# A change to a kernel

A Trainium2 kernel in raw Bass. Each change is traced through the code before it is run; then its result is given, and at the end why.

## The inputs

From the reference program:

~~~python
D_MODEL = 1024
BATCH = 1
SEQ = 512
DEPTH = 2
N_MIXERS = 2
N_A_LAYERS = (DEPTH + 1) // 2
N_B_LAYERS = DEPTH // 2
ATT_HEADS = 16
ATT_KV_HEADS = 4
HEAD_DIM = D_MODEL // ATT_HEADS
GROUP = ATT_HEADS // ATT_KV_HEADS
IDX_HEADS = 8
IDX_DIM = 64
TOPK_MAX = 256
Q_BLOCK = 128
ROPE_THETA = 10000.0
Q_COLS = ATT_HEADS * HEAD_DIM
KV_COLS = ATT_KV_HEADS * HEAD_DIM
IQ_COLS = IDX_HEADS * IDX_DIM
IK_COLS = IDX_DIM
IW_COLS = IDX_HEADS
IN_COLS = Q_COLS + 2 * KV_COLS + IQ_COLS + IK_COLS + IW_COLS
RWKV_HEAD = 64
RWKV_HEADS = D_MODEL // RWKV_HEAD
DECAY_LORA = 64
ICL_LORA = 64
GATE_LORA = 160
LNX_EPS = 64e-5
D_FF = 4 * D_MODEL
NORM_EPS = 1e-6
DEPTH_2 = 1
MIX_WIDTH = D_MODEL
CONV_WIDTH = MIX_WIDTH // 2
CONV_GROUPS = 8
CONV_K = 3
MLSTM_HEADS = 4
MLSTM_V_DIM = (MIX_WIDTH - CONV_WIDTH) // MLSTM_HEADS
MLSTM_QK_DIM = MLSTM_V_DIM // 2
CHUNK = 128
D_FF_2 = 2816
FFN_RESIDUAL_SCALE = 0.5
EPS = 1e-6
NEG_INF = -1e30
W_IN_COLS = sum(IN_SIZES)
def setup_inputs(seed=0):
    out = dict(first_inputs(seed))
    for name, value in second_inputs(seed + 1).items():
        if name != "x":
            out[name + "_2"] = value
    return out
def setup_inputs(seed=0):
    import zlib
    import numpy as np
    out = dict(_drawn_inputs(seed))
    spreads = {}
    factors = {'rwkv_w1': 6.418,
     'rwkv_w2': 6.699,
     'rwkv_lnx_w': 4.32,
     'rwkv_lnx_b': 3.651,
     'conv_b_2': 4.972,
     'gate_i_bias_2': 8.0,
     'mlstm_norm_2': 3.249,
     'norm_ffn2_post_2': 3.633}
    for name, (base, spread) in spreads.items():
        noise = np.random.default_rng([zlib.crc32(name.encode()), seed]).standard_normal(out[name].shape)
        drawn = base * np.exp(spread * noise) if base else spread * noise
        out[name] = __import__('jax').numpy.asarray(drawn.astype(out[name].dtype))
    for name, factor in factors.items():
        out[name] = (out[name] * factor).astype(out[name].dtype)
    return out
~~~

## The kernel

This version passes the check below. Parts that the changes do not touch are left out, as marked.

~~~python
import numpy as np
from contextlib import ExitStack
from itertools import chain
import concourse.bass as bass
from concourse import mybir
from concourse.alu_op_type import AluOpType as ALU
F32 = mybir.dt.float32
F32R = mybir.dt.float32r
I32 = mybir.dt.int32
ACT = mybir.ActivationFunctionType
AX = mybir.AxisListType
P = 128
T = 512
D = 1024
KT = D // P
NB = T // P
HD = 64
PIECE = 2048
NEG = -1e30
SCORE_OUT = float(np.float32(-3.0e38))
SCORE_TAKEN = float(np.float32(-3.3e38))
# ... lines 22 to 24 left out
Q_COLS, KV_COLS, IQ_COLS, IK_COLS, IW_COLS = 1024, 256, 512, 64, 8
# ... lines 26 to 38 left out
def constants():
    i = np.arange(P)
    k, m = i[:, None], i[None, :]
    c = {}
    c["ident"] = (k == m)
    c["ones"] = np.ones((P, P))
    c["swap"] = (k == (m // 64) * 64 + (m % 64 + 32) % 64)
    c["blockones"] = (k // 64 == m // 64)
    c["causal_bias"] = np.where(m <= k, 0.0, NEG)
    c["causal_score"] = np.where(m <= k, 0.0, SCORE_OUT)
    c["s_lt_t"] = (k < m)
    c["s_le_t"] = (k <= m)
    c["s_ge_t"] = (k >= m)
    for lv in range(LEVELS):
        b = 1 << lv
        level = (k // (2 * b) == m // (2 * b)) & (k // b % 2 == 1) & (m // b % 2 == 0)
        if lv:
            c[f"level{lv}"] = level[:, np.arange(P) // b % 2 == 0]
# ... lines 57 to 62 stand in the diff
        hr[2 * j, j * P:j * P + 64] = 1
        hr[2 * j + 1, j * P + 64:(j + 1) * P] = 1
    c["head_row"] = hr
    rr = np.zeros((P, 4 * P))
    for h in range(4):
        rr[[h, 32 + h], h * P:(h + 1) * P] = 1
    c["row_pick"] = rr
    c["eps"] = np.concatenate([np.full((P, 1), 1e-6), np.full((P, 1), 64e-5)], 1)
    reset = np.ones((P, T))
    reset[:, ::P] = 0
    c["chunk_start"] = reset
    return {n: np.asarray(a, np.float32) for n, a in c.items()}
def rope_table():
    inv = (1.0 / (np.float32(10000.0) ** (np.arange(0, HD, 2, dtype=np.float32) / np.float32(HD)))).astype(np.float32)
    ang = np.arange(T, dtype=np.float32)[:, None] * inv[None, :]
    cos, sin = np.cos(ang).astype(np.float32).T, np.sin(ang).astype(np.float32).T
# ... lines 79 to 85 stand in the diff
          "mix": ["s_le_t", "s_ge_t", "row_pick"]}
def const_group(g):
    return np.concatenate([_CONST[n] for n in GROUPS[g]], 1)
class Signal:
    def __init__(self, sem, step, told):
        self.sem, self.step, self.n, self.value, self.told = sem, step, 0, {}, told
    def tick(self, *events):
        self.n += self.step
        for e in events:
            assert e not in self.value, e
            self.value[e] = self.n
        return self.sem, self.step
    def at(self, event):
        return self.sem, self.value[event] if event in self.value else self.told[event] if self.told else 1
    def now(self):
        return self.sem, self.n
class Banks:
    def __init__(self, bufs):
        self.bufs, self.turn, self.kept, self.holder, self.free = bufs, -1, set(), {}, {}
    def take(self, use, keep=False):
        self.turn = (self.turn + 1) % 8
        while self.turn in self.kept:
            self.turn = (self.turn + 1) % 8
        if keep:
            self.kept.add(self.turn)
        self.holder[use] = self.turn
        return self.turn
# ... lines 113 to 118 left out
class Signals:
    def __init__(self, new):
# ... lines 121 to 143 left out
        self.vector_step = new("vector_step")
# ... lines 145 to 155 left out
        self.rope_cos = new("rope_cos")
        self.rope_sin = new("rope_sin")
        self.roped = new("roped")
        self.scored = new("scored")
        self.relu = new("score_relu")
        self.score = new("score_added")
        self.top = new("top_found")
        self.bias = new("bias_ready")
# ... lines 164 to 169 stand in the diff
        self.pt_dve = new("prob_t_by_vector")
        self.valued = new("valued")
        self.v_kept = new("v_kept")
        self.u_sq = new("u_squared")
        self.u_hi = new("u_hi_written")
        self.u_lo = new("u_lo_written")
# ... lines 176 to 227 left out
class Kernel:
    def __init__(self, nc, io, told):
# ... lines 230 to 233 left out
        self.bank = Banks([self.ctx.enter_context(nc.psum_tensor(f"bank{i}", [P, T], F32)) for i in range(8)])
# ... lines 235 to 238 left out
        self.stat = self.sb("stat", [P, 6, NB])
# ... lines 240 to 244 left out
        self.scratch = [self.sb(f"scratch{i}", [P, T]) for i in range(6)]
        self.squares = self.scratch[0:4]
# ... lines 247 to 257 left out
    def sb(self, name, shape, dt=F32, ctx=None, **kw):
        return (ctx or self.ctx).enter_context(self.nc.sbuf_tensor(name, shape, dt, **kw))
    def constants(self, group, ctx=None, **kw):
        t = self.sb(f"const_{group}", [P, sum(_CONST[n].shape[1] for n in GROUPS[group])], F32, ctx, **kw)
        at = 0
# ... lines 263 to 267 left out
    def c(self, name, rows=P):
        return self.consts[name][0:rows, :]
# ... lines 270 to 284 left out
def plan_weights(io):
# ... lines 286 to 295 left out
    ki = w_in[:, o3:o3 + 64].rearrange("(k p) n -> p k n", p=P)
# ... lines 297 to 355 left out
        for n, (rows, at, nk, cols, width, src) in enumerate(parts):
# ... lines 357 to 364 left out
def cut_hi(k, until):
    act, s = k.act, k.s
    while k.cut["act"] <= min(until, len(k.pieces) - 1):
# ... lines 368 to 378 left out
        if name == "q":
            for q in range(4):
                r_, h_ = (t[:, 512 * q:512 * q + 512] for t in (raw, k.Wh[w]))
                act.activation(h_.rearrange("p (i u c) -> p u i c", u=2, i=4), r_.rearrange("p (u i c) -> p u i c", u=2, i=4),
                               ACT.Copy).then_inc(*s.w_hi.tick((i, q), *([i] if q == 3 else [])))
        else:
            act.activation(k.Wh[w][:, 0:n], raw[:, 0:n], ACT.Copy).then_inc(*s.w_hi.tick(i))
# ... lines 386 to 413 left out
def take(k, use, signal, event, keep=False):
    b = k.bank.take(use, keep)
    if b in k.bank.free:
        freed_by, freed_at = k.bank.free[b]
        k.pe.wait_ge(*freed_by.at(freed_at))
    k.bank.frees(use, signal, event)
    return k.bank[use]
# ... lines 421 to 488 left out
def operand_scalar(k, stage, j, gain, ready, used=()):
# ... lines 490 to 492 left out
    k.act.activation(k.Hh[:, j, :], k.X[:, j, :], ACT.Copy, scale=gain).then_inc(*k.s.h_hi.tick((stage, j)))
# ... lines 494 to 497 left out
def square_scalar(k, stage, j, src, ready, adder, gained=False):
    act, s = k.act, k.s
    act.wait_ge(*ready[0].at(ready[1]))
    for g in range(2 if gained else 1):
        ssq = (k.ssq_, k.ssq2_)[g]
        scale = k.vec("final_norm", j) if g else 1.0
        if j == 0:
            act.activation(ssq[:, :], src, ACT.Square, scale=scale).then_inc(*s.squared.tick((stage, j, g)))
# ... lines 506 to 509 left out
        act.activation(k.squares[slot][:, :], src, ACT.Square, scale=scale).then_inc(*s.squared.tick((stage, j, g)))
def add_square(k, engine, adder, stage, j, gained=False):
    if j == 0:
        return
    for g in range(2 if gained else 1):
# ... lines 515 to 521 left out
        engine.tensor_tensor(ssq[:, :], ssq[:, :], k.squares[slot][:, :], ALU.add).then_inc(*adder.tick((stage, j, g)))
# ... lines 523 to 532 left out
def root_scalar(k, stage):
    act, s = k.act, k.s
    act.wait_ge(*s.ssq_summed.at(stage))
    act.activation(k.stat[:, 0, :], k.bank[stage, "ssq"][:, 0:NB], ACT.Sqrt, bias=k.c("eps")[:, 0:1],
                   scale=1.0 / D).then_inc(*s.root.tick(stage))
def rstd_vector(k, stage):
    dve, s = k.dve, k.s
    dve.wait_ge(*s.root.at(stage))
    dve.reciprocal(k.stat[:, 0, :], k.stat[:, 0, :]).then_inc(*s.rstd.tick(stage))
# ... lines 542 to 544 left out
    k.dve.tensor_tensor(k.diag[:, :, :], k.c("ident").unsqueeze(1).to_broadcast([P, NB, P]),
                        k.stat[:, row, :].unsqueeze(2).to_broadcast([P, NB, P]),
                        ALU.mult).then_inc(*k.s.diag.tick(stage))
# ... lines 548 to 571 left out
def load_x_tensor(k):
    pe, s = k.pe, k.s
    pe.wait_ge(*s.vecs_loaded.at("all"))
    ident = k.c("ident")
    out = take(k, "vecs", s.vecs, "vecs")
    pe.transpose(out[:, 0:P], k.vecs_in[:, 0, :], ident)
    pe.transpose(out[:, P:VROWS], k.vecs_in[0:VROWS - P, 1, :],
                 ident[0:VROWS - P, 0:VROWS - P]).then_inc(*s.turned.tick("vecs"))
    for j in range(KT):
# ... lines 581 to 583 left out
        for t in range(NB):
            mm = pe.transpose(out[:, t * P:(t + 1) * P], k.xin[:, t, j * P:(j + 1) * P], ident)
# ... lines 586 to 604 left out
def store_tensor(k, x_event):
    pe, s = k.pe, k.s
    for t in range(NB):
        for half in range(2):
            out = take(k, ("x_out", t, half), s.x, ("out", t, half))
            for jj in range(4):
                j = half * 4 + jj
                pe.wait_ge(*s.x.at(x_event(j)))
                mm = pe.transpose(out[:, jj * P:(jj + 1) * P], k.X[:, j, t * P:(t + 1) * P], k.c("ident"))
# ... lines 614 to 623 left out
        k.sp.dma_start(k.io["out"][0][t * P:(t + 1) * P, :], k.xout[:, t, :]).then_inc(*k.s.stored.tick(t))
    k.sp.wait_ge(*k.s.stored.at(NB - 1))
WIDTH = [P * (b + 1) for b in range(NB)]
ROPES = ["ki"] + [("qi", o) for o in range(4)] + [("q", o) for o in range(KT)] + [("k", o) for o in range(2)]
ROUNDS = TOPK // 8
STEPS = IDX_HEADS + ROUNDS + 1
# ... lines 630 to 651 stand in the diff
    if n >= 3:
        act.wait_ge(*s.roped.at(ROPES[n - 3]))
    act.activation(k.scratch[n % 3][:, :], k.bank[rope_strip(name)][:, :], ACT.Copy).then_inc(*s.rope_raw.tick(name))
def rope_tensor(k, name):
    pe, s, n = k.pe, k.s, ROPES.index(name)
    out = take(k, ("swap", name), s.rope_sin, name)
    pe.wait_ge(*s.rope_raw.at(name))
    pe.matmul(out[:, :], k.c("swap"), k.scratch[n % 3][:, :], start=True, stop=True).then_inc(*s.swapped.tick(name))
def rope_vector(k, name):
    dve, s, n = k.dve, k.s, ROPES.index(name)
    dve.wait_ge(*s.swapped.at(name))
    if n == 0:
        dve.wait_ge(*s.rstd.at("rope"))
    if n >= 3:
        dve.wait_ge(*s.roped.at(ROPES[n - 3]))
# ... lines 667 to 674 stand in the diff
    pool.wait_ge(*s.rope_cos.at(name))
    pool.wait_ge(*s.rope_sin.at(name))
    pool.tensor_tensor(out, out, k.scratch[3 + n % 3][:, :], ALU.add).then_inc(*s.roped.tick(name))
def index_step_tensor(k, step):
    pe, s, h = k.pe, k.s, step
    if h >= IDX_HEADS:
        return
    p0 = HD * (h % 2)
    for b in range(1, NB):
        out = take(k, ("score", h, b), s.relu, (h, b))
        pe.wait_ge(*s.roped.at(("qi", h // 2)))
        pe.matmul(out[:, 0:WIDTH[b]], k.QI[p0:p0 + HD, h // 2, b * P:(b + 1) * P], k.KI[p0:p0 + HD, 0:WIDTH[b]],
                  start=True, stop=True).then_inc(*s.scored.tick((h, b)))
def index_step_scalar(k, step):
# ... lines 689 to 691 left out
    for b in range(1, NB):
# ... lines 693 to 695 left out
        act.activation(k.rel[b - 1][:, 0:WIDTH[b]], k.bank["score", h, b][:, 0:WIDTH[b]], ACT.Relu).then_inc(*s.relu.tick((h, b)))
def index_step_vector(k, step):
    dve, s = k.dve, k.s
    if step < IDX_HEADS:
        h = step
        for b in range(1, NB):
            w = k.WI[:, b, h:h + 1]
            dve.wait_ge(*s.relu.at((h, b)))
            if h == 0:
                dve.wait_ge(*s.wi.at("wi"))
                dve.tensor_scalar(k.SC[b][:, :], k.rel[b - 1][:, 0:WIDTH[b]], w, None, ALU.mult).then_inc(*s.score.tick((h, b)))
            else:
                dve.wait_ge(*s.score.at((h - 1, b)))
                dve.scalar_tensor_tensor(out=k.SC[b][:, :], in0=k.rel[b - 1][:, 0:WIDTH[b]], scalar=w, in1=k.SC[b][:, :],
                                         op0=ALU.mult, op1=ALU.add).then_inc(*s.score.tick((h, b)))
    elif step < IDX_HEADS + ROUNDS:
        r = step - IDX_HEADS
        if r == 0:
            for b in range(1, NB):
# ... lines 715 to 717 left out
                dve.tensor_tensor(d, d, k.c("causal_score"), ALU.add).then_inc(*s.top.tick(("left", -1, b)))
        for b in range(1, NB):
            dve.wait_ge(*s.top.at(("left", r - 1, b)))
            dve.max(k.top[b][:, :], k.SC[b][:, :]).then_inc(*s.top.tick(("max", r, b)))
        for b in range(1, NB):
            dve.wait_ge(*s.top.at(("max", r, b)))
            dve.match_replace(k.SC[b][:, :], k.top[b][:, :], k.SC[b][:, :], SCORE_TAKEN).then_inc(*s.top.tick(("left", r, b)))
    elif step == IDX_HEADS + ROUNDS:
# ... lines 726 to 829 stand in the diff
    i, wh, wl = take_weights(k, "ki")
    for kt in range(KT):
        pe.wait_ge(*s.h_lo.at(("dsa", kt)))
        w = slice(kt * 136, kt * 136 + P)
        mm = mm3(pe, out[:, :], wh[:, w], wl[:, w], k.Hh[:, kt, :], k.Hl[:, kt, :], kt == 0, kt == KT - 1)
    mm.then_inc(*s.linear.tick(("dsa", "ki")))
    rstd_sum_tensor(k, "dsa", s.ssq_pool)
# ... lines 837 to 839 left out
        mm = mm3(pe, out[:, :], wh[:, w], wl[:, w], k.Hh[:, kt, :], k.Hl[:, kt, :], kt == 0, kt == KT - 1)
    mm.then_inc(*s.linear.tick(("dsa", "wi"), ("piece", i)))
    rstd_spread_tensor(k, "dsa", s.rstd, "rope")
# ... lines 843 to 845 left out
    for t in range(NB):
        mm = pe.transpose(out[:, 32 * t:32 * t + 32], k.rel[0][quad, t * P:t * P + P], k.c("ident")[quad, quad])
    mm.then_inc(*s.wi_turned.tick("wi"))
    pe.wait_ge(*s.dsa_loaded.at("dsa"))
    rope_tensor(k, "ki")
# ... lines 851 to 855 left out
    linear_tensor(k, "dsa_qi", "qi", KT, 1, k.Hh, k.Hl, s.h_lo, lambda kt: ("dsa", kt),
                  lambda o: (s.rope_raw, ("qi", o)), swap_before("qi"))
    rope_tensor(k, ("qi", 3))
# ... lines 859 to 881 left out
    vout = [take(k, ("dsa", "v", t), s.v_kept, ("dsa", t), keep=True) for t in range(NB)]
    for k0 in range(0, KT, 4):
# ... lines 884 to 890 left out
        for t in range(NB):
            for kt in range(k0, k0 + 4):
                w, ts = slice((kt - k0) * 512 + KV_COLS, (kt - k0) * 512 + 512), slice(t * P, t * P + P)
                mm = mm3(pe, vout[t][:, 0:KV_COLS], k.Hh[:, kt, ts], k.Hl[:, kt, ts], wh[:, w], wl[:, w], kt == 0, kt == KT - 1)
# ... lines 895 to 905 left out
def dsa_scalar(k):
# ... lines 907 to 909 left out
    act.dma_start(k.rope_t[:, :], k.io["rope"]).then_inc(*s.dsa_loaded.tick("dsa"))
    cut_hi(k, k.turn("act", "ki") + 1)
# ... lines 912 to 914 left out
    act.activation(k.rel[0][quad, :], k.bank["dsa", "wi"][quad, :], ACT.Copy).then_inc(*s.wi_raw.tick("wi"))
    rope_scalar(k, "ki")
    linear_scalar(k, "qi", KT, 1, lambda o: rope_scalar(k, ("qi", o)))
# ... lines 918 to 922 left out
                for o in range(4):
                    rope_scalar(k, ("q", 4 * g + o))
            for step in range(done, done + 5):
                index_step_scalar(k, step)
            done += 5
    for k0 in range(0, KT, 4):
        cut_hi(k, k.turn("act", "kv") + 1)
    for o in range(2):
        rope_scalar(k, ("k", o))
    for t in range(NB):
# ... lines 933 to 940 stand in the diff
    dve, s = k.dve, k.s
    rstd_vector(k, "dsa")
    rope3 = k.rope_t[:, :].rearrange("p (c t) -> p c t", c=2)
    dve.wait_ge(*s.rstd_spread.at("dsa"))
    dve.wait_ge(*s.dsa_loaded.at("dsa"))
    dve.tensor_tensor(rope3, rope3, k.bank["dsa", "rstd"][:, :].unsqueeze(1).to_broadcast([P, 2, T]),
                      ALU.mult).then_inc(*s.rstd.tick("rope"))
    dve.wait_ge(*s.wi_turned.at("wi"))
    dve.scalar_tensor_tensor(
        out=k.WI[:, :, :], in0=k.bank["dsa", "wi_t"][:, 0:P].rearrange("p (b h) -> p b h", b=NB)[:, :, 32 - IW_COLS:32],
        scalar=IDX_HEADS ** -0.5 * HD ** -0.5, in1=k.stat[:, 0, :].unsqueeze(2).to_broadcast([P, NB, IDX_HEADS]),
        op0=ALU.mult, op1=ALU.mult).then_inc(*s.wi.tick("wi"))
    rope_vector(k, "ki")
    for o in range(4):
        rope_vector(k, ("qi", o))
# ... lines 956 to 969 left out
    linear_vector(k, KT, 2, lambda o: out_proj_vector(k, "wo", "mlp0", o))
def dsa_gpsimd(k):
    k.pool.wait_ge(*k.s.turned.at(("x_in", KT - 1)))
    cut_lo(k, k.turn("pool", "ki") + 1)
    rope_gpsimd(k, "ki")
# ... lines 975 to 980 stand in the diff
            if k0:
                for o in range(4):
                    rope_gpsimd(k, ("q", 4 * g + o))
    for k0 in range(0, KT, 4):
# ... lines 985 to 990 stand in the diff
def gain_of(k, stage, j):
    if stage == "ffn1":
        return k.gain2[:, j:j + 1]
    name, at = GAIN[stage]
    return k.vec(name, at + j)
# ... lines 996 to 1003 left out
def out_proj_vector(k, stage, then, o, before=None):
    dve, s = k.dve, k.s
    dve.wait_ge(*s.linear.at((stage, o)))
    dve.tensor_tensor(k.X[:, o, :], k.bank[stage, o][:, :], k.X[:, o, :], ALU.add).then_inc(*s.x.tick((stage, o)))
# ... lines 1008 to 1026 left out
def mlp_vector(k, l, then):
# ... lines 1028 to 1033 left out
    for g in range(2):
        def up(o):
            u = k.scratch[(NU * g + o) % 6]
# ... lines 1037 to 1044 left out
        def down(o):
            dve.wait_ge(*s.linear.at((("down", l, g), o)))
            dve.tensor_tensor(k.X[:, o, :], k.bank[("down", l, g), o][:, :], k.X[:, o, :],
                              ALU.add).then_inc(*s.x.tick((("down", l, g), o)))
        linear_vector(k, KT, NU // 4, up, None if g else rstd)
        linear_vector(k, NU, 2, (lambda o: out_proj_vector(k, ("down", l, 1), then, o)) if g else down)
def mlp_scalar(k, l, then):
# ... lines 1052 to 1055 left out
    for g in range(2):
        def up(o):
            u = k.scratch[(NU * g + o) % 6]
# ... lines 1059 to 1063 left out
            act.activation(k.Uh[:, o, :], u[:, :], ACT.Copy).then_inc(*s.u_hi.tick((l, g, o)))
# ... lines 1065 to 1097 left out
def ffn_vector(k, tag, x_event, then):
# ... lines 1099 to 1106 left out
    for g, nu in enumerate(NF):
        slot = lambda f: k.scratch[(NF[0] * g + f) % 6][:, :]
        def gate_scaled(f):
            dve.wait_ge(*s.silu.at((tag, g, f)))
            dve.tensor_tensor(slot(f), slot(f), k.rb, ALU.mult).then_inc(*s.vector_step.tick((tag, g, f)))
        def gate_up(o):
# ... lines 1113 to 1123 left out
            dve.wait_ge(*s.vector_step.at((tag, g, f)))
# ... lines 1125 to 1130 left out
        def out(o):
# ... lines 1132 to 1135 left out
            else:
                dve.wait_ge(*s.f_out.at((tag, 0, o)))
                dve.tensor_tensor(k.Y[:, o, :], k.Y[:, o, :], b, ALU.add).then_inc(*s.f_out.tick((tag, 1, o)))
# ... lines 1139 to 1142 left out
def ffn_scalar(k, tag, then):
# ... lines 1144 to 1149 left out
    for g, nu in enumerate(NF):
        def gate_up(o):
# ... lines 1152 to 1160 left out
            act.activation(k.Fh[:, f, :], u, ACT.Copy).then_inc(*s.u_hi.tick((tag, g, f)))
# ... lines 1162 to 1171 left out
def final_norm_vector(k, n):
    dve, s, st = k.dve, k.s, k.stat
    if n == 1:
        sums = k.bank["ffn1", "ssq"][:, 0:2 * NB].rearrange("p (r t) -> p r t", r=2)
        rstd_vector(k, "ffn1")
        dve.tensor_tensor(st[:, 1, :], sums[:, 1, :], st[:, 0, :], ALU.mult).then_inc(*s.rstd.tick("final_of_normed"))
# ... lines 1178 to 1180 left out
        dve.reciprocal(st[:, 2, :], st[:, 2, :]).then_inc(*s.rstd.tick("second"))
# ... lines 1182 to 1193 left out
def final_norm_scalar(k):
# ... lines 1195 to 1197 left out
    act.activation(st[:, 2, :], st[:, 1, :], ACT.Sqrt, bias=k.c("eps")[:, 0:1], scale=1.0 / D).then_inc(*s.root.tick("final"))
# ... lines 1199 to 1201 left out
def post_norm_vector(k, stage, name, scale, x_event, then):
# ... lines 1203 to 1205 left out
    for j in range(KT):
# ... lines 1207 to 1211 left out
        dve.scalar_tensor_tensor(out=k.X[:, j, :], in0=r[:, :], scalar=scale, in1=k.X[:, j, :], op0=ALU.mult,
                                 op1=ALU.add).then_inc(*s.x.tick((stage, j)))
# ... lines 1214 to 1239 left out
    k.R, k.K, k.V = sbr("rw_r", [P, KT, T]), sbr("rw_k", [P, KT, T]), sbr("rw_v", [P, NB, D])
# ... lines 1241 to 1254 left out
    for c, at in ((W_, 0), (A_, HD)):
# ... lines 1256 to 1275 left out
def shift_vector(k, mix):
# ... lines 1277 to 1282 left out
    dve.tensor_scalar(o, k.H[:, j, 1:T + 1], k.omu[:, 8 * c + j:8 * c + j + 1], None, ALU.mult).then_inc(*s.vector_step.tick())
    dve.wait_ge(*s.vector_step.now())
    dve.scalar_tensor_tensor(out=o, in0=k.H[:, j, 0:T], scalar=k.vec("rwkv_mu", 8 * c + j), in1=o, op0=ALU.mult,
                             op1=ALU.add).then_inc(*s.mixed.tick(mix))
# ... lines 1287 to 1296 left out
def mix_scalar(k, c, tiles):
    for j in tiles:
# ... lines 1299 to 1303 left out
        k.act.activation(k.Hh[:, j, :], mixed(k, (c, j))[:, :], ACT.Copy).then_inc(*k.s.h_hi.tick((c, j)))
# ... lines 1305 to 1344 left out
def rwkv_vector(k):
# ... lines 1346 to 1348 left out
    dve.tensor_scalar(k.omu[:, :], k.vecs[:, mu0:mu0 + 48], -1.0, 1.0, ALU.mult, ALU.add).then_inc(*s.rw_h.tick("omu"))
# ... lines 1350 to 1372 left out
def rwkv_scalar(k, mlp_stage):
# ... lines 1374 to 1380 left out
    for g in range(2):
        for k0 in range(0, KT, 4):
            cut_hi(k, k.turn("act", "v") + 1)
            was, low = low, low + 4 * low_steps(g, k0)
            for c, end, out, fn in ((W_, 8, k.TW, ACT.Tanh), (A_, 16, k.TA, ACT.Copy)):
                if was < end <= low:
                    act.wait_ge(*s.low.at((c, KT - 1)))
                    act.activation(out[:, :], k.bank["low", c][0:HD, :], fn).then_inc(*s.low_act.tick(c))
            if (g, k0) == (1, 0):
                mix_scalar(k, R_, range(4))
        for t in range(NB):
            act.wait_ge(*s.linear.at(("rwkv_v", g)))
            act.activation(k.V[:, t, g * T:g * T + T], k.bank["rwkv_v", g, t][:, :],
                           ACT.Copy).then_inc(*s.v_kept.tick(("rwkv", g, t)))
    mix_scalar(k, R_, range(4, KT))
    def keep(stage, name, dst):
        def evacuate(o):
            act.wait_ge(*s.linear.at((stage, o)))
            act.activation(dst[:, o, :], k.bank[stage, o][:, :], ACT.Copy).then_inc(*s.r_kept.tick((name, o)))
            if name == "k":
# ... lines 1401 to 1403 left out
                act.activation(k.scratch[o % 6][:, :], k.K[:, o, :], ACT.Square,
                               scale=k.vec("rwkv_k_k", o)).then_inc(*s.k_sq.tick(o))
# ... lines 1406 to 1431 left out
    sb = lambda n, sh: k.sb(n, sh, F32, ctx)
# ... lines 1433 to 1479 left out
def core_tensor(k):
# ... lines 1481 to 1483 left out
    def prepare(j):
# ... lines 1485 to 1504 left out
        if j == 0:
            pe.wait_ge(*s.v_kept.at(("rwkv", 1, NB - 1)))
# ... lines 1507 to 1631 left out
    mm = pe.matmul(out[:, :], g2[0:32, D + j * P:D + j * P + P], k.SG[0:32, 1, :], start=False, stop=True)
    mm.then_inc(*s.linear.tick(("gate", j), *([("piece", k.g2_piece)] if j == KT - 1 else [])))
def gate_tile_scalar(k, j):
    act, s = k.act, k.s
    act.wait_ge(*s.linear.at(("gate", j)))
    act.activation(k.V[:, :, j * P:(j + 1) * P], k.bank["gate", j][:, :], ACT.Copy).then_inc(*s.gate.tick(j))
def core_vector(k):
    dve, s, c = k.dve, k.s, k.c
    W, A, CL, DC, E1, KK = (b[:, :] for b in k.scratch)
# ... lines 1641 to 1643 left out
    dve.tensor_scalar(k.omka[:, :], k.vecs[:, ka0:ka0 + KT], -0.5, 1.0, ALU.mult, ALU.add).then_inc(*s.prep.tick("omka"))
    for n, name in enumerate(("rwkv_w0", "rwkv_a0", "rwkv_k_a")):
        at = VAT[name]
# ... lines 1647 to 1651 left out
    dve.reciprocal(k.RN[:, :], k.RN[:, :]).then_inc(*s.prep.tick("rn_root"))
    def prepare(j):
        i, bt = j % 2, k.BT[:, :]
        K, R = k.K[:, j, :], k.R[:, j, :]
# ... lines 1656 to 1658 left out
        dve.tensor_scalar(W, W, decay, decay, ALU.mult, ALU.add).then_inc(*s.prep.tick(("w", j)))
        yield
        dve.wait_ge(*s.prep.at(("w", j)))
        dve.tensor_tensor_scan(CL, c("chunk_start"), W, 0.0, ALU.mult, ALU.add).then_inc(*s.prep.tick(("cl", j)))
# ... lines 1663 to 1679 left out
        dve.tensor_scalar(KK, K, k.vec("rwkv_k_k", j), None, ALU.mult).then_inc(*s.prep.tick(("kk", j)))
        if j:
            dve.wait_ge(*s.gram.at((j - 1, 1, 3)))
        dve.tensor_scalar(bt, A, k.half[:, 2 * KT + j:2 * KT + j + 1], k.omka[:, j:j + 1], ALU.mult,
                          ALU.add).then_inc(*s.prep.tick(("t1", j)))
        yield
        dve.wait_ge(*s.prep.at(("t1", j)))
        dve.tensor_tensor(K, K, bt, ALU.mult).then_inc(*s.prep.tick(("kf", j)))
# ... lines 1688 to 1702 left out
        dve.scalar_tensor_tensor(out=KK, in0=A, scalar=1.0, in1=KK, op0=ALU.add, op1=ALU.mult).then_inc(*s.prep.tick(("b", j)))
# ... lines 1704 to 1715 left out
        dve.tensor_tensor(K, K, DC, ALU.mult).then_inc(*s.prep.tick(("kt", j)))
# ... lines 1717 to 1730 left out
        dve.tensor_copy(K, A).then_inc(*s.prep.tick(("out", j)))
    def invert(j):
# ... lines 1733 to 1742 left out
        for lv in range(1, LEVELS + 1):
# ... lines 1744 to 1752 left out
            for u in range(2):
# ... lines 1754 to 1757 left out
                dve.tensor_tensor(x, x, k.bank["xm", j, lv, u][:, 0:NB * HD].rearrange("p (n b) -> p n b", b=1 << lv),
                                  ALU.add).then_inc(*s.inv.tick((j, lv, u)))
                yield
    def states(j):
        i = j % 2
        for ch in range(NB):
# ... lines 1764 to 1766 left out
            if ch < NB - 1:
                src = k.bank["next", j, ch][:, 0:P]
                dve.wait_ge(*s.state_mm.at(("next", j, ch)))
                if ch:
                    dve.wait_ge(*s.state.at((j, ch - 1)))
                    dve.tensor_tensor(S1[:, :], src, S0[:, :], ALU.add).then_inc(*s.vector_step.tick())
                    dve.wait_ge(*s.vector_step.now())
# ... lines 1774 to 1780 left out
        dve.scalar_tensor_tensor(out=k.R[:, j, :], in0=k.bank["mean", j][:, :], scalar=-1.0 / HD, in1=k.R[:, j, :], op0=ALU.mult,
                                 op1=ALU.add).then_inc(*s.centred.tick(j))
# ... lines 1783 to 1788 left out
    dve.reciprocal(k.RN[:, :], k.RN[:, :]).then_inc(*s.prep.tick("rs"))
def core_scalar(k):
    act, s, c = k.act, k.s, k.c
    W, A, CL, DC, E1, KK = (b[:, :] for b in k.scratch)
# ... lines 1793 to 1797 left out
    def prepare(j):
# ... lines 1799 to 1802 left out
        act.activation(W, k.bank["w", j][:, :], ACT.Tanh, bias=k.half[:, j:j + 1], scale=0.5).then_inc(*s.decay.tick(("w", j)))
        if j:
            act.wait_ge(*s.prep.at(("out", j - 1)))
        act.activation(A, k.bank["a", j][:, :], ACT.Tanh, bias=k.half[:, KT + j:KT + j + 1], scale=0.5).then_inc(*s.decay.tick(("a", j)))
# ... lines 1807 to 1811 left out
        act.activation(k.PM[i][:, :].unsqueeze(2), by_chunk(CL)[:, :, 63:64], ACT.Exp).then_inc(*s.exps.tick(("mid", j)))
# ... lines 1813 to 1817 left out
        act.activation(E1, DC, ACT.Exp).then_inc(*s.exps.tick(("e1", j)))
        act.activation(W, W, ACT.Exp).then_inc(*s.exps.tick(("e3", j)))
        act.activation(DC, DC, ACT.Exp, scale=-1.0).then_inc(*s.exps.tick(("e2", j)))
# ... lines 1821 to 1825 left out
        for x in range(2):
            act.wait_ge(*s.bk_turned.at((j, x)))
            act.activation(k.BK[i][:, x, :, :], k.bank["bk", j, x][:, :], ACT.Copy).then_inc(*s.bk.tick((j, x)))
# ... lines 1829 to 1831 left out
    def invert(j):
# ... lines 1833 to 1835 left out
        for lv in range(1, LEVELS + 1):
            for u in range(2):
                if lv > 1:
                    act.wait_ge(*s.x_turned.at((j, lv, u)))
                    act.activation(k.XT[i][u][:, :, :], k.bank["xt", j, lv, u][:, :], ACT.Copy).then_inc(*s.xt.tick((j, lv, u)))
# ... lines 1841 to 1844 left out
    def states(j):
        for ch in range(NB):
            cs = slice(ch * P, ch * P + P)
            act.wait_ge(*s.state_mm.at(("rh", j, ch)))
            act.activation(k.RH[:, :], k.bank["rh", j, ch][:, 0:P], ACT.Copy).then_inc(*s.state_act.tick(("rh", j, ch)))
            yield
            act.wait_ge(*s.state_mm.at(("sa", j, ch)))
            act.activation(k.SA[:, :], k.bank["sa", j, ch][:, 0:P], ACT.Copy).then_inc(*s.state_act.tick(("sa", j, ch)))
            yield
            act.wait_ge(*s.state_mm.at(("y", j, ch)))
            act.activation(k.R[:, j, cs], k.bank["y", j, ch][:, 0:P], ACT.Copy).then_inc(*s.state_act.tick(("y", j, ch)))
# ... lines 1856 to 1868 left out
    act.activation(k.RN[:, :], k.bank["var"][0:16, :], ACT.Sqrt, bias=c("eps")[0:16, 1:2], scale=1.0 / HD).then_inc(*s.rw_root.tick("var"))
# ... lines 1870 to 1895 left out
def rwkv_out_vector(k):
    dve, s = k.dve, k.s
    def lower(j):
        dve.wait_ge(*s.h_hi.at(("rwkv_wo", j)))
        dve.tensor_tensor(k.Hl[:, j, :], k.scratch[j % 6][:, :], k.Hh[:, j, :], ALU.subtract).then_inc(*s.h_lo.tick(("rwkv_wo", j)))
    for j in range(KT):
# ... lines 1902 to 1907 left out
        dve.scalar_tensor_tensor(out=o, in0=o, scalar=k.vec("rwkv_lnx_b", j), in1=k.K[:, j, :], op0=ALU.add,
                                 op1=ALU.add).then_inc(*s.mixed.tick(("bonus", j)))
        dve.wait_ge(*s.mixed.at(("bonus", j)))
        dve.wait_ge(*s.gate.at(j))
        dve.tensor_tensor(by_chunk(o), by_chunk(o), k.V[:, :, j * P:(j + 1) * P], ALU.mult).then_inc(*s.mixed.tick(("gated", j)))
# ... lines 1913 to 1916 left out
def rwkv_out_scalar(k):
# ... lines 1918 to 1920 left out
    for j in range(KT):
        act.wait_ge(*s.mixed.at(("gated", j)))
        act.activation(k.Hh[:, j, :], k.scratch[j % 6][:, :], ACT.Copy).then_inc(*s.h_hi.tick(("rwkv_wo", j)))
# ... lines 1924 to 1928 left out
NH, DK = 4, 64
FWD, BWD = slice(0, 32), slice(32, 64)
MX_ITEMS = [(h, d, n, si) for h in range(NH) for d in range(2)
# ... lines 1932 to 1934 left out
    sb = lambda n, sh: k.sb(n, sh, F32, ctx)
    k.const_mix = k.constants("mix", ctx)
    k.QK, k.V, k.OS = sb("mx_qk", [P, 4, T]), sb("mx_v", [P, NB, T]), sb("mx_o", [P, 4, T])
# ... lines 1938 to 1959 left out
        mm = pe.transpose(out[:, HD * t:HD * t + HD], k.e[:, t * P:t * P + P], k.c("ident", HD)[:, 0:HD])
    mm.then_inc(*s.row_turned.tick("ct"))
def gate_rows_scalar(k):
# ... lines 1963 to 1967 left out
    act.activation(k.e[:, :], k.e[:, :], ACT.Exp, scale=-1.0).then_inc(*s.gate_act.tick("exp_abs"))
# ... lines 1969 to 1975 left out
    act.activation(k.en[:, :], k.dz[:, :], ACT.Exp, scale=-1.0).then_inc(*s.gate_act.tick("en"))
def gate_rows_vector(k):
# ... lines 1978 to 1986 left out
    dve.tensor_scalar(u, e, 1.0, None, ALU.add).then_inc(*s.row.tick("one_more"))
# ... lines 1988 to 1990 left out
    dve.tensor_scalar(u, u, -1.0, None, ALU.add).then_inc(*s.row.tick())
    dve.wait_ge(*s.row.now())
    dve.tensor_scalar(dz, u, 0.0, None, ALU.is_equal).then_inc(*s.row.tick())
    dve.wait_ge(*s.row.now())
    dve.tensor_tensor(u, u, dz, ALU.add).then_inc(*s.row.tick())
    dve.wait_ge(*s.row.now())
    dve.reciprocal(u, u).then_inc(*s.row.tick())
    yield
    dve.wait_ge(*s.row.now())
    dve.tensor_tensor(l, l, u, ALU.mult).then_inc(*s.row.tick())
    dve.wait_ge(*s.row.now())
    dve.tensor_tensor(l, l, dz, ALU.add).then_inc(*s.row.tick())
    dve.wait_ge(*s.row.now())
    dve.tensor_tensor(l, l, e, ALU.mult).then_inc(*s.row.tick())
    dve.wait_ge(*s.row.now())
    dve.scalar_tensor_tensor(out=lf, in0=lf, scalar=0.0, in1=l, op0=ALU.min, op1=ALU.subtract).then_inc(*s.row.tick())
    dve.wait_ge(*s.row.now())
    dve.tensor_tensor_scan(u, k.ones_r[:, :], lf, 0.0, ALU.mult, ALU.add).then_inc(*s.row.tick())
    yield
    dve.wait_ge(*s.row.now())
    dve.tensor_tensor(cn, cn, u, ALU.subtract).then_inc(*s.row.tick())
    dve.wait_ge(*s.row.now())
    dve.tensor_tensor_scan(l, cn, cn, -3.0e38, ALU.max, ALU.max).then_inc(*s.row.tick())
    dve.wait_ge(*s.row.now())
    dve.tensor_tensor(u, u, l, ALU.add).then_inc(*s.row.tick())
    yield
    dve.tensor_copy(k.e[:, :], cn).then_inc(*s.row.tick())
    dve.wait_ge(*s.row.now())
# ... lines 2019 to 2024 left out
    dve.tensor_copy(k.CT[:, :, :], k.bank["mx_ct"][:, 0:NB * HD]).then_inc(*s.row.tick("ct"))
# ... lines 2026 to 2032 left out
        mm = mm3(pe, out[:, :], wh[:, w], wl[:, w], k.Hh[:, kt, :], k.Hl[:, kt, :], kt == 0, kt == KT - 1)
# ... lines 2034 to 2057 left out
def mlstm_tensor(k):
    pe, s, c, N = k.pe, k.s, k.c, len(MX_ITEMS)
    den = take(k, "den", s.gate_act, "den", keep=True)
    for m in range(N + MX_AHEAD):
        if m < N:
            h, d, n, si = MX_ITEMS[m]
            if n == 0:
                if d == 0:
                    p0 = DK * (h % 2)
# ... lines 2067 to 2141 left out
def mlstm_scalar(k):
    act, s, N = k.act, k.s, len(MX_ITEMS)
    for m in range(N + MX_AHEAD):
        if m < N:
            h, d, n, si = MX_ITEMS[m]
            if n == 0 and d == 0:
                for b in range(NB):
# ... lines 2149 to 2153 left out
                    act.activation(k.mx_scores[h % 2][b], k.bank["mx_score", h, b][:, :], ACT.Copy,
                                   scale=DK ** -0.5).then_inc(*s.mx_score.tick((h, b)))
# ... lines 2156 to 2168 left out
    act.activation(k.u[0:32, :], k.bank["head_squares"][0:32, :], ACT.Sqrt, bias=k.c("eps")[0:32, 0:1],
                   scale=1.0 / P).then_inc(*s.gate_act.tick("head_root"))
# ... lines 2171 to 2232 left out
def mlstm_vector(k):
    dve, s, N = k.dve, k.s, len(MX_ITEMS)
# ... lines 2235 to 2382 left out
def program(nc, arrays, told=None):
# ... lines 2384 to 2399 left out
~~~

## The check

Each version is built for the chip and then run in the instruction-level simulator with its race detector on. The run must end, and the outputs must be finite and agree with the reference within bounds. A version can fail by a data race, a semaphore race, a deadlock, NaN or inf, wrong values, a read of memory that it has not written, or a refusal by the build. The simulator fills memory that was never written with NaN and refuses most reads of bytes that still belong to an earlier tile.

## Change 1, to the kernel above

~~~diff
--- before.py
+++ after.py
@@ -57,6 +57,7 @@
         else:
             c["level0"], c["level0T"] = level, level.T
     c["head_col"] = np.concatenate([np.zeros((P, 16)), (i < 64)[:, None], (i >= 64)[:, None], np.zeros((P, 14))], 1)
+    c["halves"] = np.concatenate([k < 64, k >= 64], 1)
     c["one_col"] = np.concatenate([np.zeros((P, 32)), np.ones((P, 1)), np.zeros((P, 31))], 1)
     hr = np.zeros((P, KT * P))
     for j in range(KT):
@@ -79,7 +80,7 @@
     return np.concatenate([np.concatenate([cos] * 4, 0), np.concatenate([-sin, sin] * 2, 0)], 1)
 _CONST = constants()
 GROUPS = {"core": ["ident", "ones", "eps", "one_col"],
-          "dsa": ["swap", "causal_bias", "causal_score"],
+          "dsa": ["swap", "causal_bias", "causal_score", "halves"],
           "rwkv": ["blockones", "s_lt_t", "s_le_t"] + [f"level{lv}" for lv in range(LEVELS)]
                   + ["level0T", "head_col", "head_row"],
           "scan": ["chunk_start"],
@@ -164,6 +165,8 @@
         self.logits = new("logits")
         self.shifted = new("logits_biased")
         self.exp = new("exponents")
+        self.recip = new("sums_inverted")
+        self.padded = new("other_half_zero")
         self.prob = new("normalised")
         self.prob_turned = new("prob_turned")
         self.pt_act = new("prob_t_by_scalar")
@@ -630,22 +633,22 @@
 def dsa_memory(k, ctx):
     sb = lambda n, sh, dt=F32: k.sb(n, sh, dt, ctx)
     k.rope_t = sb("rope", [P, 2 * T])
-    k.Q, k.K, k.V = sb("q_t", [P, KT, T]), sb("k_t", [P, 2, T]), sb("v", [P, NB, KV_COLS])
+    k.Q, k.K, k.V = sb("q_t", [P, KT, T]), sb("k_t", [P, 2, 2, T]), sb("v", [P, NB, 2, 2, P])
     k.QI, k.KI, k.WI = sb("qi_t", [P, 4, T]), sb("ki_t", [P, T]), sb("wi", [P, NB, IW_COLS])
     k.const_dsa = k.constants("dsa", ctx)
     k.SC = [sb(f"score{b}", [P, WIDTH[b]]) for b in range(NB)]
     k.BI = [k.c("causal_bias")] + [sb(f"bias{b}", [P, WIDTH[b]]) for b in range(1, NB)]
     k.top = [sb(f"top{b}", [P, 8]) for b in range(NB)]
-    k.small = sb("softmax", [P, 8, 4])
-    k.Pm = [sb(f"prob{i}", [P, T]) for i in range(4)]
-    k.PT = [sb(f"prob_t{i}", [P, T]) for i in range(3)]
+    k.small = sb("softmax", [P, 8, 3, 2])
+    k.Pm = [[sb(f"prob{i}{u}", [P, T]) for u in range(2)] for i in range(4)]
+    k.PT = [[k.scratch[2 * i + u] for u in range(2)] for i in range(3)]
     k.rel = [sb(f"relu{i}", [P, T]) for i in range(3)]
 def rope_strip(name):
     return ("dsa_qi", name[1]) if name[0] == "qi" else ("dsa", name)
 def rope_out(k, name):
     if name == "ki":
         return k.KI[:, :]
-    return {"qi": k.QI, "q": k.Q, "k": k.K}[name[0]][:, name[1], :]
+    return {"qi": k.QI, "q": k.Q}[name[0]][:, name[1], :]
 def rope_scalar(k, name):
     act, s, n = k.act, k.s, ROPES.index(name)
     act.wait_ge(*s.linear.at(rope_strip(name)))
@@ -667,8 +670,21 @@
     dve.tensor_tensor(k.scratch[3 + n % 3][:, :], k.bank["swap", name][:, :], k.rope_t[:, T:2 * T],
                       ALU.mult).then_inc(*s.rope_sin.tick(name))
 def rope_gpsimd(k, name):
-    pool, s, n, out = k.pool, k.s, ROPES.index(name), rope_out(k, name)
+    pool, s, n = k.pool, k.s, ROPES.index(name)
     pool.wait_ge(*s.rope_raw.at(name))
+    if name[0] == "k" and name != "ki":
+        for u in range(2):
+            pool.scalar_tensor_tensor(out=k.K[:, name[1], u, :], in0=k.scratch[n % 3][:, :], scalar=k.c("halves")[:, u:u + 1],
+                                      in1=k.rope_t[:, 0:T], op0=ALU.mult, op1=ALU.mult).then_inc(
+                *s.rope_cos.tick((name, u), *([name] if u else [])))
+        pool.wait_ge(*s.rope_cos.at(name))
+        pool.wait_ge(*s.rope_sin.at(name))
+        for u in range(2):
+            out = k.K[:, name[1], u, :]
+            pool.scalar_tensor_tensor(out=out, in0=k.scratch[3 + n % 3][:, :], scalar=k.c("halves")[:, u:u + 1], in1=out,
+                                      op0=ALU.mult, op1=ALU.add).then_inc(*s.roped.tick(*([name] if u else [])))
+        return
+    out = rope_out(k, name)
     if n == 0:
         pool.wait_ge(*s.rstd.at("rope"))
     pool.tensor_tensor(out, k.scratch[n % 3][:, :], k.rope_t[:, 0:T], ALU.mult).then_inc(*s.rope_cos.tick(name))
@@ -726,104 +742,110 @@
         for b in range(1, NB):
             dve.wait_ge(*s.top.at(("left", ROUNDS - 1, b)))
             dve.tensor_scalar(k.BI[b][:, :], k.SC[b][:, :], SCORE_TAKEN, NEG, ALU.not_equal, ALU.mult).then_inc(*s.bias.tick(b))
-ITEMS = [(q, u, b) for q in range(KT) for u in range(2) for b in range(NB)]
-TURNED, SUMMED = 3, 5
+UNITS = [(q, b) for q in range(KT) for b in range(NB)]
+RECIP, TURNED, SUMMED = 1, 3, 4
 def attention_tensor(k):
-    pe, s, N = k.pe, k.s, len(ITEMS)
+    pe, s, N = k.pe, k.s, len(UNITS)
     sums = [take(k, ("o", q), s.h_lo, ("wo", q), keep=True) for q in range(2)]
     for n in range(N + SUMMED):
         if n < N:
-            q, u, b = ITEMS[n]
-            p0 = HD * u
-            out = take(k, ("logits", n), s.shifted, n)
+            q, b = UNITS[n]
             pe.wait_ge(*s.roped.at(("q", q)))
             pe.wait_ge(*s.roped.at(("k", q // 4)))
-            pe.matmul(out[:, 0:WIDTH[b]], k.Q[p0:p0 + HD, q, b * P:(b + 1) * P], k.K[p0:p0 + HD, q // 4, 0:WIDTH[b]],
-                      start=True, stop=True).then_inc(*s.logits.tick(n))
+            for u in range(2):
+                out = take(k, ("logits", n, u), s.shifted, (n, u))
+                pe.matmul(out[:, 0:WIDTH[b]], k.Q[:, q, b * P:(b + 1) * P], k.K[:, q // 4, u, 0:WIDTH[b]],
+                          start=True, stop=True).then_inc(*s.logits.tick((n, u)))
         if TURNED <= n < N + TURNED:
             m = n - TURNED
-            b = ITEMS[m][2]
-            out = take(k, ("prob_t", m), s.pt_act if m % 2 else s.pt_dve, m)
-            pe.wait_ge(*s.prob.at(m))
-            for j in range(b + 1):
-                mm = pe.transpose(out[:, j * P:(j + 1) * P], k.Pm[m % 4][:, j * P:(j + 1) * P], k.c("ident"))
-            mm.then_inc(*s.prob_turned.tick(m))
+            b = UNITS[m][1]
+            for u in range(2):
+                out = take(k, ("prob_t", m, u), s.pt_act if u else s.pt_dve, m)
+                pe.wait_ge(*s.prob.at((m, u)))
+                for j in range(b + 1):
+                    mm = pe.transpose(out[:, j * P:(j + 1) * P], k.Pm[m % 4][u][:, j * P:(j + 1) * P], k.c("ident"))
+                mm.then_inc(*s.prob_turned.tick((m, u)))
         if SUMMED <= n:
             m = n - SUMMED
-            q, u, b = ITEMS[m]
-            out, kvh = sums[q % 2], 2 * (q // 4) + u
-            if u == 0 and b == 0 and q >= 2:
+            q, b = UNITS[m]
+            if b == 0 and q >= 2:
                 pe.wait_ge(*s.h_lo.at(("wo", q - 2)))
             if m == 0:
                 pe.wait_ge(*s.v_kept.at(("dsa", NB - 1)))
-            if m % 2:
-                pe.wait_ge(*s.pt_act.at(m))
-            else:
-                pe.wait_ge(*s.pt_dve.at(m))
+            pe.wait_ge(*s.pt_dve.at(m))
+            pe.wait_ge(*s.pt_act.at(m))
             for j in range(b + 1):
-                mm = pe.matmul(out[HD * u:HD * u + HD, b * P:(b + 1) * P], k.V[:, j, kvh * HD:(kvh + 1) * HD],
-                               k.PT[m % 3][:, j * P:(j + 1) * P], start=(j == 0), stop=(j == b))
+                for u in range(2):
+                    mm = pe.matmul(sums[q % 2][:, b * P:(b + 1) * P], k.V[:, j, q // 4, u, :], k.PT[m % 3][u][:, j * P:(j + 1) * P],
+                                   start=(j == 0 and u == 0), stop=(j == b and u == 1))
             mm.then_inc(*s.valued.tick(m))
     for q in range(2):
         k.bank.give(("o", q))
         k.bank.frees(("o", q), s.h_lo, ("wo", KT - 2 + q))
 def attention_vector(k):
-    dve, s, N = k.dve, k.s, len(ITEMS)
+    dve, s, N = k.dve, k.s, len(UNITS)
     for n in range(N + SUMMED):
         if n < N:
-            b = ITEMS[n][2]
-            w, sm = WIDTH[b], k.small[:, n % 8, :]
-            dve.wait_ge(*s.logits.at(n))
-            if n >= 4:
-                dve.wait_ge(*s.prob_turned.at(n - 4))
+            b = UNITS[n][1]
             if n == 0:
                 dve.wait_ge(*s.bias.at(NB - 1))
-            if n >= 8:
-                dve.wait_ge(*s.prob.at(n - 8))
-            dve.tensor_tensor_reduce(k.Pm[n % 4][:, 0:w], k.bank["logits", n][:, 0:w], k.BI[b][:, :], -HD ** -0.5, 3.0e38,
-                                     ALU.add, ALU.min, sm[:, 0:1]).then_inc(*s.shifted.tick(n))
-        if 1 <= n < N + 1:
-            m = n - 1
-            w, sm = WIDTH[ITEMS[m][2]], k.small[:, m % 8, :]
-            dve.wait_ge(*s.exp.at(m))
-            dve.reciprocal(sm[:, 2:3], sm[:, 1:2]).then_inc(*s.vector_step.tick())
-            dve.wait_ge(*s.vector_step.now())
-            dve.tensor_scalar(k.Pm[m % 4][:, 0:w], k.Pm[m % 4][:, 0:w], sm[:, 2:3], None, ALU.mult).then_inc(*s.prob.tick(m))
-        if TURNED <= n < N + TURNED and (n - TURNED) % 2 == 0:
+            for u in range(2):
+                dve.wait_ge(*s.logits.at((n, u)))
+                if n >= 4:
+                    dve.wait_ge(*s.prob_turned.at((n - 4, u)))
+                dve.tensor_tensor_reduce(k.Pm[n % 4][u][:, 0:WIDTH[b]], k.bank["logits", n, u][:, 0:WIDTH[b]], k.BI[b][:, :],
+                                         -HD ** -0.5, 3.0e38, ALU.add, ALU.min,
+                                         k.small[:, n % 8, 0, u:u + 1]).then_inc(*s.shifted.tick((n, u)))
+        if RECIP <= n < N + RECIP:
+            m = n - RECIP
+            dve.wait_ge(*s.exp.at((m, 1)))
+            dve.reciprocal(k.small[:, m % 8, 2, :], k.small[:, m % 8, 1, :]).then_inc(*s.recip.tick(m))
+        if TURNED <= n < N + TURNED:
             m = n - TURNED
-            w = WIDTH[ITEMS[m][2]]
+            w = WIDTH[UNITS[m][1]]
             if m >= 3:
                 dve.wait_ge(*s.valued.at(m - 3))
-            dve.wait_ge(*s.prob_turned.at(m))
-            dve.tensor_copy(k.PT[m % 3][:, 0:w], k.bank["prob_t", m][:, 0:w]).then_inc(*s.pt_dve.tick(m))
+            dve.wait_ge(*s.prob_turned.at((m, 0)))
+            dve.tensor_copy(k.PT[m % 3][0][:, 0:w], k.bank["prob_t", m, 0][:, 0:w]).then_inc(*s.pt_dve.tick(m))
         if SUMMED <= n:
-            q, u, b = ITEMS[n - SUMMED]
-            if u == 1 and b == NB - 1:
+            q, b = UNITS[n - SUMMED]
+            if b == NB - 1:
                 dve.wait_ge(*s.h_hi.at(("wo", q)))
                 dve.tensor_tensor(k.Hl[:, q, :], k.bank["o", q % 2][:, :], k.Hh[:, q, :],
                                   ALU.subtract).then_inc(*s.h_lo.tick(("wo", q)))
 def attention_scalar(k):
-    act, s, N = k.act, k.s, len(ITEMS)
+    act, s, N = k.act, k.s, len(UNITS)
     for n in range(N + SUMMED):
         if n < N:
-            w, sm = WIDTH[ITEMS[n][2]], k.small[:, n % 8, :]
-            act.wait_ge(*s.shifted.at(n))
-            act.activation(k.Pm[n % 4][:, 0:w], k.Pm[n % 4][:, 0:w], ACT.Exp, bias=sm[:, 0:1], scale=-1.0,
-                           accum_out=sm[:, 1:2]).then_inc(*s.exp.tick(n))
-        if TURNED <= n < N + TURNED and (n - TURNED) % 2:
+            w = WIDTH[UNITS[n][1]]
+            for u in range(2):
+                act.wait_ge(*s.shifted.at((n, u)))
+                if n >= 8:
+                    act.wait_ge(*s.recip.at(n - 8))
+                p = k.Pm[n % 4][u][:, 0:w]
+                act.activation(p, p, ACT.Exp, bias=k.small[:, n % 8, 0, u:u + 1], scale=-1.0,
+                               accum_out=k.small[:, n % 8, 1, u:u + 1]).then_inc(*s.exp.tick((n, u)))
+        if TURNED <= n < N + TURNED:
             m = n - TURNED
-            w = WIDTH[ITEMS[m][2]]
+            w = WIDTH[UNITS[m][1]]
             if m >= 3:
                 act.wait_ge(*s.valued.at(m - 3))
-            act.wait_ge(*s.prob_turned.at(m))
-            act.activation(k.PT[m % 3][:, 0:w], k.bank["prob_t", m][:, 0:w], ACT.Copy).then_inc(*s.pt_act.tick(m))
+            act.wait_ge(*s.prob_turned.at((m, 1)))
+            act.activation(k.PT[m % 3][1][:, 0:w], k.bank["prob_t", m, 1][:, 0:w], ACT.Copy).then_inc(*s.pt_act.tick(m))
         if SUMMED <= n:
-            q, u, b = ITEMS[n - SUMMED]
-            if u == 1 and b == NB - 1:
+            q, b = UNITS[n - SUMMED]
+            if b == NB - 1:
                 act.wait_ge(*s.valued.at(n - SUMMED))
                 if q == 0:
                     act.wait_ge(*s.linear.at(("dsa", "v", NB - 1)))
                 act.activation(k.Hh[:, q, :], k.bank["o", q % 2][:, :], ACT.Copy).then_inc(*s.h_hi.tick(("wo", q)))
+def attention_gpsimd(k):
+    pool, s = k.pool, k.s
+    for n, (q, b) in enumerate(UNITS):
+        pool.wait_ge(*s.recip.at(n))
+        for u in range(2):
+            p = k.Pm[n % 4][u][:, 0:WIDTH[b]]
+            pool.tensor_scalar(p, p, k.small[:, n % 8, 2, u:u + 1], None, ALU.mult).then_inc(*s.prob.tick((n, u)))
 def dsa_tensor(k):
     pe, s = k.pe, k.s
     out = take(k, ("dsa", "ki"), s.rope_raw, "ki")
@@ -933,8 +955,11 @@
         act.wait_ge(*s.linear.at(("dsa", "v", t)))
         if t == 0:
             act.wait_ge(*s.rstd.at("dsa"))
-        act.activation(k.V[:, t, :], k.bank["dsa", "v", t][:, 0:KV_COLS], ACT.Copy,
-                       scale=k.stat[:, 0, t:t + 1]).then_inc(*s.v_kept.tick(("dsa", t)))
+            act.wait_ge(*s.padded.at("v"))
+        heads = k.bank["dsa", "v", t][:, 0:KV_COLS].rearrange("p (a u d) -> p a u d", a=2, u=2)
+        for u in range(2):
+            act.activation(k.V[:, t, :, u, HD * u:HD * u + HD], heads[:, :, u, :], ACT.Copy,
+                           scale=k.stat[:, 0, t:t + 1]).then_inc(*s.v_kept.tick(*([("dsa", t)] if u else [])))
     attention_scalar(k)
     linear_scalar(k, "wo", KT, 2, lambda o: out_proj_scalar(k, "wo", "mlp0", o))
 def dsa_vector(k):
@@ -975,6 +1000,8 @@
     linear_gpsimd(k, "qi", KT, 1)
     for o in range(4):
         rope_gpsimd(k, ("qi", o))
+    k.pool.memset(k.V[:, :, :, :, :], 0.0).then_inc(*k.s.padded.tick("v"))
+    k.pool.wait_ge(*k.s.padded.at("v"))
     for g in range(2):
         for k0 in range(0, KT, 4):
             cut_lo(k, k.turn("pool", "q") + 1)
@@ -985,6 +1012,7 @@
         cut_lo(k, k.turn("pool", "kv") + 1)
     for o in range(2):
         rope_gpsimd(k, ("k", o))
+    attention_gpsimd(k)
     linear_gpsimd(k, "wo", KT, 2)
 GAIN = {"mlp0": ("mlp_norm", 0), "mlp1": ("mlp_norm", 8), "rwkv": None, "mix": ("norm_mix_pre_2", 0),
         "ffn2": ("norm_ffn2_pre_2", 0)}
~~~

### Trace

1. The diff in order.
- `constants`: new `halves`, [P, 2], added to group "dsa".
- `Signals`: new `recip` and `padded`.
- `dsa_memory`: K becomes [P,2,2,T], V [P,NB,2,2,P], `small` [P,8,3,2], and Pm eight tiles. PT becomes views of `k.scratch[0..5]`.
- `rope_out`: drops "k".
- `rope_gpsimd`: new masked branch for "k".
- Attention: units (q, b), both heads u per unit. SUMMED goes from 5 to 4. Full 128-row matmuls. New `attention_gpsimd` scales Pm.
- `dsa_scalar`: V is written in two strided halves after `padded`.
- `dsa_gpsimd`: V memset, then `attention_gpsimd` before wo.

2. Space. K grows 4096 to 8192 bytes, V 4096 to 8192, Pm 8192 to 16384, `small` 128 to 192; PT gives back 6144 and `halves` adds 8. The net is +10312 bytes per partition. The total rests on omitted allocations and cannot be formed.

3. Is `halves` loaded before Pool reads it? `k < 64` is [128,1], so the concatenation is [128,2]. In `rope_gpsimd("ki")` Pool waits `rstd.at("rope")`, which DVE ticks after `dsa_loaded.at("dsa")`. The constant load itself is in omitted lines. Unchanged `k.c("swap")`, from the same tile, is used by PE after that same event, so the event covers the tile. `c("halves")[:, u:u+1]` is a [P,1] scalar.

4. K rope. ROPES gives ("k",0) n=13 and ("k",1) n=14. For n=13 Pool waits `rope_raw`, then writes K[:,0,0] and K[:,0,1] from scratch1 times mask times cos. `rope_cos` gets events (name,0), then (name,1) with name. Names are distinct from earlier events, so the assertion in `tick` holds. Pool waits `rope_cos.at(name)` and `rope_sin.at(name)`, then adds scratch4 times mask in place. The wait covers the same-engine read after write. `roped` names the second increment, so PE sees both halves. The name test excludes "ki", whose first character is also "k". All operands are SBUF fp32. The Trainium skill bars Pool from PSUM; it does not list `scalar_tensor_tensor` for Pool, so a small doubt remains.

5. V. Pool memsets all 2048 elements, four free dimensions that are contiguous. ACT waits `padded` at t=0 and its later copies follow. For u=0 the output is V[:,t,:,0,0:64] and for u=1 V[:,t,:,1,64:128]; input views are [P,2,64], with the same shapes. Does the memset hit earlier data? `dsa_gpsimd` begins with the wait on the last x transpose, so loading buffers are finished. PE waits `v_kept.at(("dsa",3))`, named on the u=1 tick. Every V byte is written.

6. Arithmetic. Q tile q holds two heads in 128 rows; K with u has zeros in the other 64 rows, so the contraction leaves head u. Old kvh was 2*(q//4)+u; the new index [q//4][u] selects the same head. For sums, lhsT V has zero columns outside 64u..64u+63, so both u add into one 128-row output correctly. For b=0: j=0,u=0 start, u=1 stop. For b=3: eight matmuls, start only on the first. Each start clears bits of the bank, but earlier b ranges are complete and their data stay, as the Trainium skill's PSUM page says. No two groups are open together.

7. Does PT overlap a live rope buffer? PT[1][0] is scratch2, PT[2][1] is scratch5; ("k",1) uses both, while logits for q=0 wait only `roped.at(("k",0))`. The first PT write waits `prob_turned`, behind `prob.at((0,0))`, ticked by Pool after `rope_gpsimd(("k",1))` in its strict FIFO. Each Q7 core finishes its earlier share first, and completion joins all eight, so the last scratch reads are done. The PE swap read and DVE sine write of n=14 precede that Pool work through `rope_sin`. At the other end, mlp0 squares write scratch only after x from wo, whose matmuls follow the last `valued` matmul in PE order, which the skill's TensorE page states for completion. The alias is ordered.

8. Pm and small. At n=4 DVE rewrites Pm[0][u] after `prob_turned.at((0,u))`, after Pool's scaling and PE's read. Row 0 at n=8 was read by exp 0, and DVE waited `exp.at((0,1))` at iteration 1. Row 1 at n=8 waits `recip.at(0)`. Row 2 for m=8 is written at iteration 9, where DVE has already waited `prob_turned.at((5,1))`, beyond prob 0. At the tail, m=31 is written at iteration 32, after waiting for unit 27; its slot's user was 23. Reciprocal waits (m,1), and ACT's FIFO covers (m,0). Pool waits `recip`, which follows exp. The removed `vector_step` wait is replaced by `recip`.

9. PT reuse. At m=3 both copies wait `valued.at(0)`. PE waits both `pt_dve` and `pt_act` before unit m. DVE reads only the u=0 bank and ACT only the u=1 bank, each after its own turned event.

10. Banks and deadlock. Two are kept, leaving six, and steady iterations take L0, L1, T0, T1. At n=10, L0 gets the bank of T(5,0), freed by `pt_dve(5)` at DVE iteration 8; T(7,0) gets that of L(9,0), freed by `shifted((9,0))`. DVE iteration 9 needs `prob_turned(5)`, PE iteration 8. PE iteration 10 needs prob 7: recip at DVE iteration 8, exp at ACT iteration 7. Its sum of unit 6 needs PT copies at iteration 9, which need `valued(3)`, PE iteration 7. At n=7, ACT waits `valued(3)`, in PE iteration 7, needing PT copy 3 from iteration 6; DVE then waits `h_hi`. At n=12, b=0, q=2 of unit 8 waits `h_lo(("wo",0))`, DVE iteration 7. For the tail, n=35 sums unit 31 after copies at n=34. Every dependency points backward. The give of vout banks is in omitted, unchanged lines, and their `v_kept` event is still ticked.

11. Pool neighbours. wo cutting beyond the first piece now follows attention on Pool. PE needs wo pieces only after attention, and Pool needs only DVE's `recip` there, so no circle forms. Logits need only earlier Pool work.

12. Weighing. No fault follows from the printed lines. The riskiest access is PT in scratch2 and scratch5 against the rope of ("k",1); `pe.wait_ge(*s.prob.at((m, u)))`, fed by Pool after that rope, closes it. The remaining doubt is a refusal over space or the Pool operand form. The forecast is a pass.

Verdict before the run: it passes the check (chance of passing: 84 in 100).

### Result

The version was refused by the build.

~~~text
ValueError: I-3155: Engine Pool is invalid for TensorScalarPtr instruction. Must be DVE. A scalar_tensor_tensor runs only on the Vector engine (DVE), and the compiler refuses the program. Use nc.vector.scalar_tensor_tensor
  line 2417, in program: build(k)
  line 2336, in build: dsa_gpsimd(k)
  line 1014, in dsa_gpsimd: rope_gpsimd(k, ("k", o))
  line 677, in rope_gpsimd: pool.scalar_tensor_tensor(out=k.K[:, name[1], u, :], in0=k.scratch[n % 3][:, :], scalar=k.c("halves")[:, u:u + 1],
~~~

## Trying a fix

The message refuses the call at line 677: Pool may not run the TensorScalarPtr instruction that `scalar_tensor_tensor` emits; only DVE may. Step 4 left this as a small doubt. The call came with the new branch of `rope_gpsimd` for ("k", o), reached from line 1014 in `dsa_gpsimd`. The second loop, with `in1=out`, has the same slip; every other printed `scalar_tensor_tensor` is on `dve`. A repair has to supply both masked K tiles from operations that the engine issuing them may run. Keeping them on Pool preserves the queue order on which the scratch reuse of `k.PT` rests. The product and the sum can be formed once with `tensor_tensor` in half 0, and the masks applied with `tensor_scalar`, half 1 first, since the mask of half 0 overwrites its source.

~~~diff
--- before.py
+++ after.py
@@ -674,14 +674,13 @@
     pool.wait_ge(*s.rope_raw.at(name))
     if name[0] == "k" and name != "ki":
-        for u in range(2):
-            pool.scalar_tensor_tensor(out=k.K[:, name[1], u, :], in0=k.scratch[n % 3][:, :], scalar=k.c("halves")[:, u:u + 1],
-                                      in1=k.rope_t[:, 0:T], op0=ALU.mult, op1=ALU.mult).then_inc(
-                *s.rope_cos.tick((name, u), *([name] if u else [])))
+        out = k.K[:, name[1], 0, :]
+        pool.tensor_tensor(out, k.scratch[n % 3][:, :], k.rope_t[:, 0:T], ALU.mult).then_inc(*s.rope_cos.tick(name))
         pool.wait_ge(*s.rope_cos.at(name))
         pool.wait_ge(*s.rope_sin.at(name))
-        for u in range(2):
-            out = k.K[:, name[1], u, :]
-            pool.scalar_tensor_tensor(out=out, in0=k.scratch[3 + n % 3][:, :], scalar=k.c("halves")[:, u:u + 1], in1=out,
-                                      op0=ALU.mult, op1=ALU.add).then_inc(*s.roped.tick(*([name] if u else [])))
+        pool.tensor_tensor(out, out, k.scratch[3 + n % 3][:, :], ALU.add).then_inc(*s.roped.tick())
+        for u in (1, 0):
+            pool.wait_ge(*s.roped.now())
+            pool.tensor_scalar(k.K[:, name[1], u, :], out, k.c("halves")[:, u:u + 1], None,
+                               ALU.mult).then_inc(*s.roped.tick(*([] if u else [name])))
         return
     out = rope_out(k, name)
~~~

No `scalar_tensor_tensor` is left on Pool. The `roped` count grows by three per K tile, the event names the last, and only Pool ticks it, so `now()` is exact; each wait orders a read after a write or the overwrite after half 1's read. No memory is added. The new risk is that Pool refuses `tensor_scalar` with a [P, 1] operand, a form that `attention_gpsimd` already uses, or that an attention fault was hidden. A pass is the likelier result. Chance of passing: 82 in 100.

The patched version passed the check.

The run confirms that the build accepts the masked K rope as `tensor_tensor` and `tensor_scalar` on Pool and that every value and order check holds; the patched version was not run on a chip. It cures the fault and keeps the masked keys on Pool. It gives up the fused multiply and add, and puts a wait before each mask. No run tested those two waits apart, so the need for the second is not proven.

## Why change 1 failed

The rule is the message's own: the form of instruction has to be legal on the engine that issues it, whatever its operands and waits. Before the change the K rope used only `pool.tensor_tensor`, for the product with cos and the sum with the sine part, so the question did not arise. The refused branch held four fused instructions per K tile, eight over both.

On a chip. The build refuses this version, so no program exists and nothing reaches a chip.

The trace in hindsight. Step 4 went wrong. It reached the right instruction and checked its events, its mask and its SBUF operands. It then left open, as a small doubt, whether Pool may run the form at all, and step 12 carried that doubt under a forecast of a pass. That all operands are SBUF fp32 settles that Pool can reach them, not that it may run the form.

The printed code gave a warning. Every printed `scalar_tensor_tensor` in the passing kernel is issued from `dve`, while the printed Pool arithmetic there is `pool.tensor_tensor`. That is evidence, not the rule, but it made the form on Pool new to the printed code, and the build decides legality before any ordering counts. The added `pool.tensor_scalar` was new there as well, and the run of the patched version shows that it is accepted.

The counts recheck: +10312 bytes in step 2, and n=13 and n=14 in step 4. The PT alias in scratch, called the riskiest access in step 12, stays in the patched version and passes.

To carry over. When a change issues a form of instruction on an engine where the passing kernel is not seen to issue it, settle first whether the build accepts that form there; `scalar_tensor_tensor` is accepted on DVE and refused on Pool.
